# New home and earlier load for the final norm's gain row in the MoE tail

A Trainium2 kernel in raw Bass, reviewed for correctness before it was run.

## The reference

~~~python
import jax, jax.numpy as jnp
from jax import lax
import numpy as np
D_MODEL = 1024
BATCH = 1
SEQ = 512
DEPTH = 2
CHUNK = 64
HEAD_DIM = 64
A_HEADS = 8
A_LEFT_CHUNKS = 8
A_BAND = (A_LEFT_CHUNKS + 1) * CHUNK
REL_CLIP = 128
A_WIDTH = A_HEADS * HEAD_DIM
B_HEADS = 8
B_KV_HEADS = 2
B_WINDOW = 128
B_LEFT_CHUNKS = B_WINDOW // CHUNK - 1
B_BAND = (B_LEFT_CHUNKS + 1) * CHUNK
B_WIDTH = B_HEADS * HEAD_DIM
B_KV_WIDTH = B_KV_HEADS * HEAD_DIM
N_BRANCHES = 2
IN_COLS = 3 * A_WIDTH + B_WIDTH + 2 * B_KV_WIDTH + N_BRANCHES * D_MODEL
D_FF = 2816
N_EXPERTS = 8
TOP_K = 2
D_FF_EXPERT = 1408
N_DENSE = (DEPTH + 1) // 2
N_MOE = DEPTH // 2
EPS = 1e-6
NEG_INF = -1e30
kernel_name = "hybrid_chunk_relpos_swa_sink_moe"
def rmsnorm(x, g):
    xf = x.astype(jnp.float32)
    y = xf * lax.rsqrt(jnp.mean(xf * xf, axis=-1, keepdims=True) + EPS)
    return (y * g.astype(jnp.float32)).astype(x.dtype)
def band_gather(t, n_left):
    nc = t.shape[1]
    tp = jnp.pad(t, ((0, 0), (n_left, 0), (0, 0), (0, 0), (0, 0)))
    return jnp.concatenate([tp[:, i:i + nc] for i in range(n_left + 1)], axis=2)
def band_valid(nc, n_left, band):
    key_chunk = jnp.arange(nc)[:, None] + (jnp.arange(band) // CHUNK)[None, :] - n_left
    return key_chunk >= 0
def chunk_relpos_attention(q, k, v, rel_bias):
    b, s, h, d = q.shape
    nc = s // CHUNK
    qc = q.reshape(b, nc, CHUNK, h, d)
    kb = band_gather(k.reshape(b, nc, CHUNK, h, d), A_LEFT_CHUNKS)
    vb = band_gather(v.reshape(b, nc, CHUNK, h, d), A_LEFT_CHUNKS)
    scores = jnp.einsum('bnqhd,bnkhd->bnhqk', qc, kb,
                        preferred_element_type=jnp.float32) * (d ** -0.5)
    dist = jnp.arange(CHUNK)[:, None] + A_LEFT_CHUNKS * CHUNK - jnp.arange(A_BAND)[None, :]
    idx = jnp.clip(dist, -REL_CLIP, REL_CLIP) + REL_CLIP
    bias = rel_bias.astype(jnp.float32)[:, idx]
    valid = band_valid(nc, A_LEFT_CHUNKS, A_BAND)
    scores = jnp.where(valid[None, :, None, None, :], scores + bias[None, None], NEG_INF)
    probs = jax.nn.softmax(scores, axis=-1)
    out = jnp.einsum('bnhqk,bnkhd->bnqhd', probs.astype(v.dtype), vb)
    return out.reshape(b, s, h * d)
def swa_sink_alibi_attention(q, k, v, sinks):
    b, s, hq, d = q.shape
    hkv = k.shape[2]
    g = hq // hkv
    nc = s // CHUNK
    qc = q.reshape(b, nc, CHUNK, hkv, g, d)
    kb = band_gather(k.reshape(b, nc, CHUNK, hkv, d), B_LEFT_CHUNKS)
    vb = band_gather(v.reshape(b, nc, CHUNK, hkv, d), B_LEFT_CHUNKS)
    scores = jnp.einsum('bnqhgd,bnkhd->bnhgqk', qc, kb,
                        preferred_element_type=jnp.float32) * (d ** -0.5)
    slopes = jnp.exp2(-8.0 * jnp.arange(1, hq + 1, dtype=jnp.float32) / hq).reshape(hkv, g)
    dist = (jnp.arange(CHUNK)[:, None] + B_LEFT_CHUNKS * CHUNK
            - jnp.arange(B_BAND)[None, :]).astype(jnp.float32)
    alibi = -slopes[:, :, None, None] * jnp.abs(dist)[None, None]
    valid = band_valid(nc, B_LEFT_CHUNKS, B_BAND)
    scores = jnp.where(valid[None, :, None, None, None, :], scores + alibi[None, None], NEG_INF)
    sink = sinks.astype(jnp.float32).reshape(hkv, g)[None, None, :, :, None, None]
    m = jnp.maximum(jnp.max(scores, axis=-1, keepdims=True), sink)
    e = jnp.exp(scores - m)
    probs = e / (jnp.sum(e, axis=-1, keepdims=True) + jnp.exp(sink - m))
    out = jnp.einsum('bnhgqk,bnkhd->bnqhgd', probs.astype(v.dtype), vb)
    return out.reshape(b, s, hq * d)
def swiglu(h, w_gate, w_up, w_down):
    return (jax.nn.silu(h @ w_gate) * (h @ w_up)) @ w_down
def moe_swiglu(h, w_router, w_gate, w_up, w_down):
    logits = (h @ w_router).astype(jnp.float32)
    top_v, top_i = lax.top_k(logits, TOP_K)
    top_w = jax.nn.softmax(top_v, axis=-1)
    combine = jnp.sum(jax.nn.one_hot(top_i, N_EXPERTS, dtype=jnp.float32)
                      * top_w[..., None], axis=-2).astype(h.dtype)
    out = jnp.zeros_like(h)
    for e in range(N_EXPERTS):
        out = out + combine[..., e:e + 1] * swiglu(h, w_gate[e], w_up[e], w_down[e])
    return out
def mixer_block(h, w_in, b_gate, rel_bias, sinks, w_branch_a, w_branch_b, w_out):
    b, s, _ = h.shape
    proj = h @ w_in
    offs = [int(o) for o in np.cumsum([A_WIDTH, A_WIDTH, A_WIDTH, B_WIDTH, B_KV_WIDTH, B_KV_WIDTH])]
    qa, ka, va, qb, kb, vb, gate_logits = jnp.split(proj, offs, axis=-1)
    ya = chunk_relpos_attention(qa.reshape(b, s, A_HEADS, HEAD_DIM),
                                ka.reshape(b, s, A_HEADS, HEAD_DIM),
                                va.reshape(b, s, A_HEADS, HEAD_DIM), rel_bias)
    yb = swa_sink_alibi_attention(qb.reshape(b, s, B_HEADS, HEAD_DIM),
                                  kb.reshape(b, s, B_KV_HEADS, HEAD_DIM),
                                  vb.reshape(b, s, B_KV_HEADS, HEAD_DIM), sinks)
    gates = jax.nn.sigmoid(gate_logits.astype(jnp.float32) + b_gate.astype(jnp.float32))
    gates = gates.reshape(b, s, N_BRANCHES, D_MODEL).astype(h.dtype)
    merged = gates[:, :, 0] * (ya @ w_branch_a) + gates[:, :, 1] * (yb @ w_branch_b)
    return merged @ w_out
def setup_inputs(seed: int = 0) -> dict:
    key = jax.random.key(seed)
    ks = jax.random.split(key, 20)
    def nrm(k, shape, scale):
        return jax.random.normal(k, shape, jnp.float32) * scale
    return {
        "x": nrm(ks[0], (BATCH, SEQ, D_MODEL), 1.0),
        "norm_mix": 1.0 + nrm(ks[1], (DEPTH, D_MODEL), 0.05),
        "w_in": nrm(ks[2], (DEPTH, D_MODEL, IN_COLS), D_MODEL ** -0.5),
        "b_gate": nrm(ks[3], (DEPTH, N_BRANCHES * D_MODEL), 0.1),
        "rel_bias": nrm(ks[4], (DEPTH, A_HEADS, 2 * REL_CLIP + 1), 0.1),
        "sinks": nrm(ks[5], (DEPTH, B_HEADS), 0.5),
        "w_branch_a": nrm(ks[6], (DEPTH, A_WIDTH, D_MODEL), A_WIDTH ** -0.5),
        "w_branch_b": nrm(ks[7], (DEPTH, B_WIDTH, D_MODEL), B_WIDTH ** -0.5),
        "w_out": nrm(ks[8], (DEPTH, D_MODEL, D_MODEL), D_MODEL ** -0.5),
        "norm_ffn": 1.0 + nrm(ks[9], (DEPTH, D_MODEL), 0.05),
        "ffn_w_gate": nrm(ks[10], (N_DENSE, D_MODEL, D_FF), D_MODEL ** -0.5),
        "ffn_w_up": nrm(ks[11], (N_DENSE, D_MODEL, D_FF), D_MODEL ** -0.5),
        "ffn_w_down": nrm(ks[12], (N_DENSE, D_FF, D_MODEL), D_FF ** -0.5),
        "w_router": nrm(ks[13], (N_MOE, D_MODEL, N_EXPERTS), D_MODEL ** -0.5),
        "moe_w_gate": nrm(ks[14], (N_MOE, N_EXPERTS, D_MODEL, D_FF_EXPERT), D_MODEL ** -0.5),
        "moe_w_up": nrm(ks[15], (N_MOE, N_EXPERTS, D_MODEL, D_FF_EXPERT), D_MODEL ** -0.5),
        "moe_w_down": nrm(ks[16], (N_MOE, N_EXPERTS, D_FF_EXPERT, D_MODEL), D_FF_EXPERT ** -0.5),
        "norm_final": 1.0 + nrm(ks[17], (D_MODEL,), 0.05),
    }
def reference(x, norm_mix, w_in, b_gate, rel_bias, sinks, w_branch_a, w_branch_b, w_out,
              norm_ffn, ffn_w_gate, ffn_w_up, ffn_w_down, w_router, moe_w_gate, moe_w_up,
              moe_w_down, norm_final):
    for layer in range(DEPTH):
        h = rmsnorm(x, norm_mix[layer])
        x = x + mixer_block(h, w_in[layer], b_gate[layer], rel_bias[layer], sinks[layer],
                            w_branch_a[layer], w_branch_b[layer], w_out[layer])
        h = rmsnorm(x, norm_ffn[layer])
        j = layer // 2
        if layer % 2 == 0:
            x = x + swiglu(h, ffn_w_gate[j], ffn_w_up[j], ffn_w_down[j])
        else:
            x = x + moe_swiglu(h, w_router[j], moe_w_gate[j], moe_w_up[j], moe_w_down[j])
    return rmsnorm(x, norm_final)
_drawn_inputs = setup_inputs
def setup_inputs(seed=0):
    import zlib
    import numpy as np
    out = dict(_drawn_inputs(seed))
    spreads = {}
    factors = {'b_gate': 3.989, 'rel_bias': 2.921, 'sinks': 3.804}
    for name, (base, spread) in spreads.items():
        noise = np.random.default_rng([zlib.crc32(name.encode()), seed]).standard_normal(out[name].shape)
        drawn = base * np.exp(spread * noise) if base else spread * noise
        out[name] = __import__('jax').numpy.asarray(drawn.astype(out[name].dtype))
    for name, factor in factors.items():
        out[name] = (out[name] * factor).astype(out[name].dtype)
    return out
~~~

## The kernel before

This version failed with a data race:

~~~text
RaceCondition: Single-core race (core 0)
WRITE(gf_row) without proper synchronization with prior op READ(m_raw) which is DVE instruction #1579, but this WRITE is only synchronized with DVE instructions through #1578. The current op is SDMA packets on HWDGE queue of SP (qSPDynamicHW) engines 0,1,2,3,4,5,6,7,8,9,10,11,12,13,14,15 (#472 on engine 0).
Prior Instruction I-6681 : DVE TensorTensor wait:S[m_hi_ready]>=R[DVE_tmp_6678] out=[dt.float32r@m_lo_set:[[5120, 128], [1, 1024]]] in=[dt.float32@m_raw_set:[[7168, 128], [1, 1024]], dt.float32@m_hi_set:[[5120, 128], [1, 1024]]] op=AluOpType.subtract  update:S[m_lo_ready]++1
Current Instruction I-1015 :  SP DMACopy wait:S[moe_done]>=1 out=[dt.float32@gf_row_set:[[1024, 128], [1, 1024]]] in=[dt.float32@g_final_row_set:[[0, 128], [1, 1024]]] queue=qSPDynamicHW mode=Copy oob_is_err=True cce_op=AluOpType.bypass single_packet=False ant_dge_precooked=True  update:S[rows_in]+=16
~~~

Parts that the change does not touch are left out, as marked.

~~~python
from contextlib import ExitStack
import concourse.bass as bass
from concourse import mybir
F32 = mybir.dt.float32
F32R = mybir.dt.float32r
BF16 = mybir.dt.bfloat16
U32 = mybir.dt.uint32
I32 = mybir.dt.int32
ALU = mybir.AluOpType
ACT = mybir.ActivationFunctionType
AX = mybir.AxisListType
P = 128
D = 1024
T = 512
DEPTH = 2
KD = D // P
TT = T // P
HEADS = 8
HD = 64
D_FF = 2816
KF = D_FF // P
REL = 128
EPS = 1e-6
SCALE = HD ** -0.5
MASKED = -1e30
UNIT = 8 * P
RAW = 4
SPL = 2
N_PROJ, N_V, N_GATE, N_BR, N_OUT = 13, 5, 16, 8, 8
U_V = N_PROJ
U_GATE = U_V + N_V
U_BR = U_GATE + N_GATE
U_OUT = U_BR + N_BR
N_MIX = U_OUT + N_OUT
N_GU = 2 * KF
DOWN_TILES = (8, 8, 6)
N_DOWN = 3 * KD
N_FFN = N_GU + N_DOWN
MIX_START = (0, N_MIX + N_FFN)
FFN_START = N_MIX
STEPS = 2 * HEADS * TT
U_ROUTER = MIX_START[1] + N_MIX
EXPERTS = 8
D_FFE = 1408
KFE = D_FFE // P
CHUNKS = (4, 4, 3)
M_RAW, M_SPL = 7, 5
M_UNITS = 8 * len(CHUNKS) + KFE
SLOTS = 2
CAP = SLOTS * P
HALVES = T // CAP
LISTS = HALVES * EXPERTS * SLOTS
PAD_H, PAD_Y = T, 2 * T
def build_kernel(nc, xT, g_mix, w_in, b_gate, rel_ext, sinks, w_a, w_b, w_out, g_ffn, w_gu, w_down, w_router,
                 moe_gu, moe_down, g_ffn_row, g_final_row, out):
    ctx = ExitStack()
    with ctx:
        def sb(name, shape, dt=F32, where=ctx):
            return where.enter_context(nc.sbuf_tensor(name, shape, dt))
        def sem(name):
            return ctx.enter_context(nc.semaphore(name))
# ... lines 62 to 80 left out
        pT_hi = sb("pT_hi", [P, 2, T], F32R, attn)
        pT_lo = sb("pT_lo", [P, 2, T], F32R, attn)
        bias = sb("bias", [P, 2 * P], F32, attn)
        bias_hi = sb("bias_hi", [P, 2, 2 * P], F32R, attn)
        bias_lo = sb("bias_lo", [P, 2, 2 * P], F32R, attn)
        flip = sb("flip", [P, P], F32, attn)
        flip_r = sb("flip_r", [P, P], F32R, attn)
        far_hi = sb("far_hi", [P, DEPTH, HEADS], F32R, attn)
        far_lo = sb("far_lo", [P, DEPTH, HEADS], F32R, attn)
        alibi = sb("alibi", [P, 2 * P], F32, attn)
        far = sb("far", [P, DEPTH, HEADS], F32, attn)
        sink = sb("sink", [P, DEPTH, HEADS], F32, attn)
        nsink = sb("nsink", [P, DEPTH, HEADS], F32, attn)
        bg = sb("bg", [P, DEPTH, N_GATE], F32, attn)
        stat = sb("stat", [P, 6, 4], F32, attn)
        attn.close()
        ffn = ExitStack()
        a_hi = sb("a_hi", [P, KF, T], F32R, ffn)
        a_lo = sb("a_lo", [P, KF, T], F32R, ffn)
        silu = sb("silu", [P, 2, T], F32, ffn)
        act = sb("act", [P, 2, T], F32, ffn)
        ffn.close()
        routed = ExitStack()
        m_raw = sb("m_raw", [P, M_RAW, UNIT], F32, routed)
        m_hi = sb("m_hi", [P, M_SPL, UNIT], F32R, routed)
        m_lo = sb("m_lo", [P, M_SPL, UNIT], F32R, routed)
        x_rows = sb("x_rows", [P, TT, D], F32, routed)
        h_rows = sb("h_rows", [P, 2, D], F32, routed)
        g_row = sb("g_row", [P, D], F32, routed)
        rt = sb("rt", [P, 12, TT, EXPERTS], F32, routed)
        r1 = sb("r1", [P, 12, TT], F32, routed)
        picks = sb("picks", [P, TT, EXPERTS], BF16, routed)
        before = sb("before", [P, P], BF16, routed)
        all_ones = sb("all_ones", [P, P], BF16, routed)
        place = sb("place", [P, TT, 2], U32, routed)
        entry = sb("entry", [P, TT, 2, 2], U32, routed)
        lists = sb("lists", [P, LISTS, 2], U32, routed)
        counts = sb("counts", [P, EXPERTS], I32, routed)
        most = sb("most", [P, 1], I32, routed)
        routed.close()
        dense.close()
        expert = ExitStack()
        xg = sb("xg", [P, SLOTS, D], F32, expert)
        xt_hi = sb("xt_hi", [P, KD, SLOTS, P], F32R, expert)
        xt_lo = sb("xt_lo", [P, KD, SLOTS, P], F32R, expert)
        m_silu = sb("m_silu", [P, SLOTS, T], F32, expert)
        m_act = sb("m_act", [P, SLOTS, T], F32, expert)
        at_hi = sb("at_hi", [P, KFE, SLOTS, P], F32R, expert)
        at_lo = sb("at_lo", [P, KFE, SLOTS, P], F32R, expert)
        y_stage = sb("y_stage", [P, SLOTS, D], F32, expert)
        y_in = sb("y_in", [P, 2, 2, D], F32, expert)
        gf_row = sb("gf_row", [P, D], F32, expert)
        expert.close()
        logits_T = y_in[:, 0, 0, 0:T]
        h_dram = nc.dram_tensor("h_dram", [T + 1, D], F32, kind="Internal").ap()
        y_dram = nc.dram_tensor("y_dram", [2 * T, D], F32, kind="Internal").ap()
        list_dram = nc.dram_tensor("list_dram", [P * LISTS, 2], U32, kind="Internal").ap()
        ps = ctx.enter_context(nc.psum_tensor("ps", [P, 8, T], F32))
        S_BANK, T_BANK, O_BANK, SUM_BANK = 2, 4, 6, 7
        SQ_BANK, H32_BANK = 2, 4
        raw_full = [sem(f"raw_full{i}") for i in range(RAW)]
        hi_ready, lo_ready = sem("hi_ready"), sem("lo_ready")
        unit_done = sem("unit_done")
        small_in = sem("small_in")
        x_in = sem("x_in")
        consts = sem("consts")
        const_step = sem("const_step")
        drained_act, drained_dve = sem("drained_act"), sem("drained_dve")
        x_updated, squared, summed = sem("x_updated"), sem("squared"), sem("summed")
        sum_bcast, rms_base, rms_ready = sem("sum_bcast"), sem("rms_base"), sem("rms_ready")
        h32_ready, h_hi_ready, h_lo_ready = sem("h32_ready"), sem("h_hi_ready"), sem("h_lo_ready")
        kq_hi_ready = sem("kq_hi_ready")
        vT_copied, vT_turned, v_hi_ready, v_lo_ready = sem("vT_copied"), sem("vT_turned"), sem("v_hi_ready"), sem("v_lo_ready")
        bias_in, bias_masked, bias_hi_ready, bias_lo_ready = sem("bias_in"), sem("bias_masked"), sem("bias_hi_ready"), sem("bias_lo_ready")
        far_hi_ready, flip_ready = sem("far_hi_ready"), sem("flip_ready")
        scores_ready, max_ready, nmax_ready = sem("scores_ready"), sem("max_ready"), sem("nmax_ready")
        sink_exp, exp_ready, denom, rcp_ready, probs_ready = sem("sink_exp"), sem("exp_ready"), sem("denom"), sem("rcp_ready"), sem("probs_ready")
        pT_ready, pT_hi_ready, pT_lo_ready, pv_done = sem("pT_ready"), sem("pT_hi_ready"), sem("pT_lo_ready"), sem("pv_done")
        y_hi_ready, y_lo_ready = sem("y_hi_ready"), sem("y_lo_ready")
        gated, merged32, merged_hi, merged_lo = sem("gated"), sem("merged32"), sem("merged_hi"), sem("merged_lo")
        silu_ready, act_ready, a_hi_ready, a_lo_ready = sem("silu_ready"), sem("act_ready"), sem("a_hi_ready"), sem("a_lo_ready")
        out_sent = sem("out_sent")
        m_full = [sem(f"m_full{i}") for i in range(M_RAW)]
        m_hi_ready, m_lo_ready, m_done = sem("m_hi_ready"), sem("m_lo_ready"), sem("m_done")
        rinv_turned, rinv_ready = sem("rinv_turned"), sem("rinv_ready")
        x_turned, x_copied = sem("x_turned"), sem("x_copied")
        logits_ready, logits_turned = sem("logits_ready"), sem("logits_turned")
        gap_ready, gap_exp = sem("gap_ready"), sem("gap_exp")
        route_consts, route_step, picks_ready, ranks_ready = sem("route_consts"), sem("route_step"), sem("picks_ready"), sem("ranks_ready")
        pads_sent, places_ready, entries_sent, lists_in, counts_ready = sem("pads_sent"), sem("places_ready"), sem("entries_sent"), sem("lists_in"), sem("counts_ready")
        pool_step = sem("pool_step")
        rows_in, h_row_ready = sem("rows_in"), sem("h_row_ready")
        h_row_sent = [sem("h_row_sent0"), sem("h_row_sent1")]
        xg_in = [sem("xg_in0"), sem("xg_in1")]
        xt_turned, xt_hi_ready, xt_lo_ready = sem("xt_turned"), sem("xt_hi_ready"), sem("xt_lo_ready")
        m_silu_ready, m_act_ready = sem("m_silu_ready"), sem("m_act_ready")
        at_turned, at_hi_ready, at_lo_ready = sem("at_turned"), sem("at_hi_ready"), sem("at_lo_ready")
        y_copied = sem("y_copied")
        y_sent = [sem("y_sent0"), sem("y_sent1")]
        stage_free = sem("stage_free")
        moe_done = sem("moe_done")
        y_back = [sem("y_back0"), sem("y_back1")]
        mixed, mix_step, sq_ready, root_ready, inv_ready, out_ready = sem("mixed"), sem("mix_step"), sem("sq_ready"), sem("root_ready"), sem("inv_ready"), sem("out_ready")
        N_SMALL = 7
        def expert_units():
            for c, nb in enumerate(CHUNKS):
# ... lines 187 to 191 left out
        UNITS = list(expert_units())
        assert len(UNITS) == M_UNITS and M_UNITS % M_RAW == 0 and M_UNITS % M_SPL == 0
        CHUNK_END = {c: {w: max(u for u, x in enumerate(UNITS) if x[0] == w and x[1] == c) for w in ("gate", "up")}
                     for c in range(len(CHUNKS))}
        Y_BANKS = (6, 2)
        DOWN0 = M_UNITS - KFE
        TURN_LAST, TURN_X = DOWN0 + 1, (DOWN0 + 3, DOWN0 + 6)
        TURNED_AT = {CHUNK_END[0]["up"] + 1: 0, CHUNK_END[1]["up"] + 1: 1, TURN_LAST: 2}
        N_SEC = EXPERTS
# ... lines 201 to 211 left out
        GATES_AT = {4 * g: g for g in range(N_GATE)}
        NORMS = 2 * DEPTH
        block = ctx.enter_context(nc.Block())
        @block.sync
        def _(sp):
            for k in range(KD):
                sp.dma_start(xs[:, k, :], xT[:, k, :]).then_inc(x_in, 16)
            sp.dma_start(gains[:, 0:DEPTH, :], g_mix).then_inc(small_in, 16)
            sp.dma_start(gains[:, DEPTH:2 * DEPTH, :], g_ffn).then_inc(small_in, 16)
            sp.dma_start(bg[:], b_gate).then_inc(small_in, 16)
            for layer in range(DEPTH):
                sp.dma_start(sink[:, layer, :], bass.AP(tensor=sinks.tensor, offset=layer * HEADS, ap=[[0, P], [1, HEADS]])).then_inc(small_in, 16)
                sp.dma_start(far[:, layer, :], bass.AP(tensor=rel_ext.tensor, offset=layer * HEADS * 384,
                                                       ap=[[0, P], [384, HEADS]]), allow_slow_non_contiguous=True).then_inc(small_in, 16)
            def load(n, src):
                if n >= RAW:
                    sp.wait_ge(lo_ready, n - RAW + 1)
                sp.dma_start(raw[:, n % RAW, 0:src.shape[1]], src).then_inc(raw_full[n % RAW], 16)
            for layer in range(DEPTH):
                n = MIX_START[layer]
                for u in range(U_BR):
                    load(n + u, w_in[layer, u])
                for i in range(N_BR // 2):
                    load(n + U_BR + 2 * i, w_a[layer, i])
                    load(n + U_BR + 2 * i + 1, w_b[layer, i])
                for u in range(N_OUT):
                    load(n + U_OUT + u, w_out[layer, u])
                if layer == 0:
                    for u in range(N_GU):
                        load(FFN_START + u, w_gu[u])
                    for u in range(N_DOWN):
                        c = 8 * (u % 3) * P
                        load(FFN_START + N_GU + u, w_down[u // 3, :, c:c + DOWN_TILES[u % 3] * P])
            load(U_ROUTER, w_router)
            sp.wait_ge(x_updated, 3 * KD)
            sp.dma_start(g_row[:], bass.AP(tensor=g_ffn_row.tensor, offset=0, ap=[[0, P], [1, D]])).then_inc(rows_in, 16)
            def expert_unit(e, u):
                what, c, j, cols = UNITS[u % M_UNITS]
                src = moe_down if what == "down" else moe_gu[c]
                row = j if what == "down" else 4 * (what == "up") + j
                sp.dma_start(m_raw[:, u % M_RAW, 0:cols], src[bass.ds(e, 1), row, :, :].rearrange("e p c -> p (e c)")
                             ).then_inc(m_full[u % M_RAW], 16)
            for u in range(M_RAW):
                expert_unit(0, u)
            def weights(first):
                with sp.Fori(0, N_SEC) as i:
                    following = (i + 1) % EXPERTS
                    for u in range(M_UNITS):
                        sp.wait_ge(m_lo_ready, i * M_UNITS + (first * M_UNITS + u + 1))
                        expert_unit(i if u + M_RAW < M_UNITS else following, u + M_RAW)
            weights(0)
            sp.wait_ge(counts_ready, 1)
            with sp.If(sp.value_load(most[0:1, 0:1], min_val=0, max_val=T) > CAP):
                weights(N_SEC)
            sp.wait_ge(moe_done, 1)
            sp.dma_start(gf_row[:], bass.AP(tensor=g_final_row.tensor, offset=0, ap=[[0, P], [1, D]])).then_inc(rows_in, 16)
            for t in range(TT):
                if t >= 2:
                    sp.wait_ge(mixed, t - 1)
                sp.dma_start(y_in[:, t % 2, :, :], y_dram[2 * t * P:2 * (t + 1) * P, :].rearrange("(p c) d -> p c d", c=2)
                             ).then_inc(y_back[t % 2], 16)
            for t in range(TT):
                sp.wait_ge(out_ready, t + 1)
                sp.dma_start(out[t * P:(t + 1) * P, :], x_rows[:, t, :]).then_inc(out_sent, 16)
            sp.wait_ge(out_sent, 16 * TT)
        @block.gpsimd
        def _(pool):
            pool.memset(ident[:], 0.0).then_inc(const_step, 1)
            pool.memset(ones[:], 1.0 / D).then_inc(consts, 1)
            pool.wait_ge(const_step, 1)
            pool.affine_select(out=ident[:], in_=ident[:], compare_op=ALU.not_equal, fill=1.0, base=0,
                               pattern=[[-1, P]], channel_multiplier=1).then_inc(consts, 1)
            pool.memset(flip[:], 0.0).then_inc(const_step, 1)
            pool.wait_ge(const_step, 2)
            pool.affine_select(out=flip[:], in_=flip[:], compare_op=ALU.not_equal, fill=1.0, base=1 - P,
                               pattern=[[1, P]], channel_multiplier=1).then_inc(consts, 1)
            pool.iota(alibi[:], [[-1, 2 * P]], base=2 * P - 1, channel_multiplier=-1,
                      allow_small_or_imprecise_dtypes=True).then_inc(const_step, 1)
            pool.wait_ge(const_step, 3)
            pool.memset(alibi[0:HD, 0:2 * HD], -MASKED).then_inc(const_step, 1)
            pool.wait_ge(const_step, 4)
            pool.memset(alibi[HD:P, 0:HD], -MASKED).then_inc(const_step, 1)
            pool.wait_ge(const_step, 5)
            pool.memset(alibi[HD:P, 3 * HD:4 * HD], -MASKED).then_inc(const_step, 1)
            pool.wait_ge(const_step, 6)
            pool.sem_inc(consts, 1)
            for i in range(DEPTH * HEADS):
                if i:
                    pool.wait_ge(bias_lo_ready, i)
                pool.dma_start(bias[:], bass.AP(tensor=rel_ext.tensor, offset=i * 384, ap=[[1, P], [1, 2 * P]])).then_inc(bias_in, 16)
                pool.wait_ge(bias_in, 16 * (i + 1))
                pool.memset(bias[HD:P, 3 * HD:4 * HD], MASKED).then_inc(bias_masked, 1)
            steps = [0]
            def one(ins):
                steps[0] += 1
                ins.then_inc(pool_step, 1)
                pool.wait_ge(pool_step, steps[0])
            pool.wait_ge(bias_masked, DEPTH * HEADS)
            pool.wait_ge(x_updated, 3 * KD)
            one(pool.memset(lists[:, :, 0], PAD_H))
            one(pool.memset(lists[:, :, 1], PAD_Y))
            pool.dma_start(list_dram.rearrange("(p c) i -> p (c i)", p=P), lists[:].rearrange("p c i -> p (c i)")
                           ).then_inc(pads_sent, 16)
            one(pool.memset(all_ones[:], 1.0))
            one(pool.memset(before[:], 1.0))
            one(pool.affine_select(out=before[:], in_=before[:], compare_op=ALU.is_gt, fill=0.0, base=0,
                                   pattern=[[1, P]], channel_multiplier=-1))
# ... lines 319 to 326 left out
            pool.sem_inc(route_consts, 1)
            one(pool.memset(h_rows[0:1, 0, :], 0.0))
            pool.dma_start(h_dram[T:T + 1, :], h_rows[0:1, 0, :]).then_inc(h_row_sent[0], 16)
            pool.wait_ge(h_row_sent[0], 16)
            pool.sem_inc(route_consts, 1)
            pool.wait_ge(pads_sent, 16)
            pool.wait_ge(places_ready, 1)
            for t in range(TT):
                for c in range(2):
                    pool.indirect_dma_start(out=list_dram, out_offset=bass.IndirectOffsetOnAxis(ap=place[:, t, c:c + 1], axis=0),
                                            in_=entry[:, t, c, :], in_offset=None).then_inc(entries_sent, 16)
            for t in range(TT):
                pool.wait_ge(h_row_ready, t + 1)
                pool.dma_start(h_dram[t * P:(t + 1) * P, :], h_rows[:, t % 2, :]).then_inc(h_row_sent[t % 2], 16)
            pool.wait_ge(entries_sent, 16 * 2 * TT)
            pool.dma_start(lists[:].rearrange("p c i -> p (c i)"), list_dram.rearrange("(p c) i -> p (c i)", p=P)
                           ).then_inc(lists_in, 16)
            pool.wait_ge(lists_in, 16)
            pool.wait_ge(h_row_sent[0], 16 * 3)
            pool.wait_ge(h_row_sent[1], 16 * 2)
            def gather(p):
                for sl in range(SLOTS):
                    pool.indirect_dma_start(out=xg[:, sl, :], out_offset=None, in_=h_dram,
                                            in_offset=bass.IndirectOffsetOnAxis(ap=lists[:, SLOTS * p + sl, 0:1], axis=0)
                                            ).then_inc(xg_in[sl], 16)
            def moves(first):
                for p in range(first, first + N_SEC):
# ... lines 354 to 361 left out
                    for sl in range(SLOTS):
                        pool.wait_ge(y_copied, SLOTS * p + SLOTS + sl + 1)
                        pool.indirect_dma_start(out=y_dram, out_offset=bass.IndirectOffsetOnAxis(ap=lists[:, SLOTS * p + sl, 1:2], axis=0),
                                                in_=y_stage[:, sl, :], in_offset=None, bounds_check=2 * T - 1,
                                                oob_is_err=False).then_inc(y_sent[sl], 16)
# ... lines 367 to 379 left out
        def _(act_):
            A = act_
# ... lines 382 to 417 left out
            for layer in range(DEPTH):
# ... lines 419 to 445 left out
                for tick in range(STEPS + 4):
# ... lines 447 to 471 left out
                    if tick >= 7 and (tick - 7) % 4 == 0:
                        hh = (tick - 7) // 4
                        H = layer * 2 * HEADS + hh
# ... lines 475 to 582 left out
        def _(V):
# ... lines 584 to 598 left out
            def rms(j, gi):
# ... lines 600 to 602 left out
                for k in range(KD + 1):
                    i = j * KD + k
                    if k < KD:
                        if k >= 2:
                            V.wait_ge(h_lo_ready, i - 1)
                        V.scalar_tensor_tensor(out=ps[:, H32_BANK + i % 2, :], in0=xs[:, k, :],
                                               scalar=gains[:, gi, k:k + 1], in1=norm[:],
                                               op0=ALU.mult, op1=ALU.mult).then_inc(h32_ready, 1)
                    if k >= 1:
                        V.wait_ge(h_hi_ready, i)
                        lo_of(h_lo[:, k - 1, :], ps[:, H32_BANK + (i - 1) % 2, :], h_hi[:, k - 1, :]).then_inc(h_lo_ready, 1)
            V.wait_ge(small_in, 16 * N_SMALL)
            V.memset(eps[:], EPS)
            V.tensor_scalar(bg[:], bg[:], 0.5, None, ALU.mult)
            V.tensor_scalar(nsink[:], sink[:], -1.0, None, ALU.mult).then_inc(consts, 1)
            V.wait_ge(consts, 5)
            V.scalar_tensor_tensor(out=alibi[:], in0=alibi[:], scalar=-1.0, in1=alibi[:], op0=ALU.mult,
                                   op1=ALU.max).then_inc(consts, 1)
            V.wait_ge(consts, 6)
# ... lines 622 to 627 left out
            for layer in range(DEPTH):
# ... lines 629 to 631 left out
                for u in range(N_PROJ):
# ... lines 633 to 635 left out
                    V.scalar_tensor_tensor(out=kq_lo[:, u, :], in0=ps[:, n % 2, :], scalar=SCALE if 4 <= u < 12 else 1.0,
                                           in1=kq_hi[:, u, :].bitcast(F32), op0=ALU.mult,
                                           op1=ALU.subtract).then_inc(drained_dve, 1)
                for u in range(N_V + 1):
# ... lines 640 to 647 left out
                def bias_split(hh):
                    if hh < HEADS:
                        H = layer * 2 * HEADS + hh
# ... lines 651 to 653 left out
                for tick in range(STEPS + 4):
# ... lines 655 to 665 left out
                    if 1 <= tick < STEPS + 1:
# ... lines 667 to 675 left out
                        V.wait_ge(rcp_ready, s + 1)
                        V.tensor_scalar(t[:, 0:nk], t[:, 0:nk], stat[:, 5, c:c + 1], None, ALU.mult).then_inc(probs_ready, 1)
                    if 2 <= tick < STEPS + 2:
                        s, st = layer * STEPS + tick - 2, step(tick - 2)
# ... lines 680 to 686 left out
                    if tick >= 7 and (tick - 7) % 4 == 0:
                        hh = (tick - 7) // 4
                        H = layer * 2 * HEADS + hh
# ... lines 690 to 694 left out
                for i in range(N_BR // 2):
# ... lines 696 to 700 left out
                    for mm in range(2):
# ... lines 702 to 705 left out
                        V.scalar_tensor_tensor(out=probs[:, 1, :], in0=gates[:, 2 * (2 * i + mm) + 1, :], scalar=1.0,
                                               in1=ps[:, zb + mm, :], op0=ALU.add, op1=ALU.mult)
                        V.scalar_tensor_tensor(out=probs[:, 0, :], in0=gates[:, 2 * (2 * i + mm), :], scalar=1.0,
                                               in1=ps[:, za + mm, :], op0=ALU.add, op1=ALU.mult).then_inc(gated, 1)
                        V.wait_ge(gated, m + 1)
                        V.tensor_tensor(probs[:, 0, :], probs[:, 0, :], probs[:, 1, :], ALU.add).then_inc(merged32, 1)
                        V.wait_ge(merged_hi, m + 1)
                        V.scalar_tensor_tensor(out=h_lo[:, 2 * i + mm, :], in0=probs[:, 0, :], scalar=0.5,
                                               in1=h_hi[:, 2 * i + mm, :].bitcast(F32), op0=ALU.mult,
                                               op1=ALU.subtract).then_inc(merged_lo, 1)
                last = n0 + N_MIX
# ... lines 717 to 724 left out
                if layer == 0:
                    for u in range(N_GU):
# ... lines 727 to 729 left out
                        if u % 2 == 1:
                            V.wait_ge(silu_ready, f + 1)
                            V.wait_ge(unit_done, n + 1)
                            if f >= 2:
                                V.wait_ge(a_lo_ready, f - 1)
                            V.tensor_tensor(act[:, f % 2, :], silu[:, f % 2, :], ps[:, n % 2, :], ALU.mult).then_inc(act_ready, 1)
                            V.wait_ge(a_hi_ready, f + 1)
                            lo_of(a_lo[:, f, :], act[:, f % 2, :], a_hi[:, f, :]).then_inc(a_lo_ready, 1)
# ... lines 738 to 763 left out
            def largest(values, chosen, top):
                link(V.tensor_reduce(top, values, AX.X, ALU.max))
                link(V.tensor_tensor(hit, values, each(top), ALU.is_equal))
                link(V.tensor_tensor(key, hit, rank8, ALU.mult))
                link(V.tensor_reduce(r1[:, 6, :], key, AX.X, ALU.max))
                link(V.tensor_tensor(chosen, key, each(r1[:, 6, :]), ALU.is_equal))
            largest(lg, first_, r1[:, 0, :])
            link(V.scalar_tensor_tensor(out=rest, in0=first_, scalar=-3.0e38, in1=lg, op0=ALU.mult, op1=ALU.add))
            largest(rest, second, r1[:, 1, :])
            V.tensor_tensor(picks[:], first_, second, ALU.add).then_inc(picks_ready, 1)
            V.tensor_tensor(r1[:, 2, :], r1[:, 1, :], r1[:, 0, :], ALU.subtract).then_inc(gap_ready, 1)
            V.wait_ge(ranks_ready, 1)
            link(V.tensor_copy(posn, ps[:, 3, 0:TT * EXPERTS].rearrange("p (t e) -> p t e", e=EXPERTS)))
            link(V.scalar_tensor_tensor(out=dest, in0=posn, scalar=float(LISTS), in1=twice_e, op0=ALU.mult, op1=ALU.add))
            for edge, add in ((P, 1), (2 * P, SLOTS * EXPERTS - 1), (3 * P, 1)):
                link(V.tensor_scalar(step_, posn, float(edge), float(add - LISTS * P), ALU.is_ge, ALU.mult))
                link(V.tensor_tensor(dest, dest, step_, ALU.add))
            for c, chosen in enumerate((first_, second)):
                link(V.tensor_tensor(key, dest, chosen, ALU.mult))
                link(V.tensor_reduce(r1[:, 10 + c, :], key, AX.X, ALU.add))
                link(V.tensor_copy(place[:, :, c], r1[:, 10 + c, :]))
# ... lines 785 to 790 left out
            link(V.reciprocal(r1[:, 4, :], r1[:, 2, :]))
            link(V.tensor_tensor(r1[:, 5, :], r1[:, 4, :], r1[:, 3, :], ALU.mult))
            V.wait_ge(rows_in, 16)
            V.wait_ge(route_consts, 2)
            for t in range(TT):
                V.wait_ge(x_copied, t + 1)
                if t >= 2:
                    V.wait_ge(h_row_sent[t % 2], 16 * (2 if t % 2 == 0 else 1))
                V.scalar_tensor_tensor(out=h_rows[:, t % 2, :], in0=x_rows[:, t, :], scalar=r1[:, 7, t:t + 1], in1=g_row[:],
                                       op0=ALU.mult, op1=ALU.mult).then_inc(h_row_ready, 1)
            def expert_lo(done, u):
                cols = UNITS[u % M_UNITS][3]
                V.wait_ge(m_hi_ready, done + (u + 1))
                V.tensor_tensor(m_lo[:, u % M_SPL, 0:cols], m_raw[:, u % M_RAW, 0:cols],
                                m_hi[:, u % M_SPL, 0:cols].bitcast(F32), ALU.subtract).then_inc(m_lo_ready, 1)
            def turned_x(done, sl):
                for hb in range(2):
                    k = slice(4 * hb, 4 * hb + 4)
                    V.wait_ge(xt_hi_ready, done + (2 * sl + hb + 1))
                    lo_of(xt_lo[:, k, sl, :], ps[:, hb, :].rearrange("p (k c) -> p k c", c=P),
                          xt_hi[:, k, sl, :]).then_inc(xt_lo_ready, 1)
            for u in range(M_SPL):
                expert_lo(0, u)
            turned_x(0, 0)
            turned_x(0, 1)
            def passes(first):
                with V.Fori(0, N_SEC) as i:
                    for u in range(M_UNITS):
                        for c in range(len(CHUNKS)):
                            if u == CHUNK_END[c]["up"]:
                                w = CHUNKS[c] * P
                                V.wait_ge(m_done, i * M_UNITS + (first * M_UNITS + u + 1))
                                for sl in range(SLOTS):
                                    V.wait_ge(m_silu_ready, i * 6 + (6 * first + SLOTS + 2 * c + sl + 1))
                                    V.wait_ge(at_turned, i * 6 + (6 * first + 2 * c + sl + 1))
                                    V.tensor_tensor(m_act[:, sl, 0:w], m_silu[:, sl, 0:w], ps[:, 2 + sl, 0:w],
                                                    ALU.mult).then_inc(m_act_ready, 1)
                        expert_lo(i * M_UNITS + first * M_UNITS, u + M_SPL)
                        if u in TURNED_AT:
                            c = TURNED_AT[u]
                            nb = CHUNKS[c]
                            for sl in range(SLOTS):
                                V.wait_ge(at_hi_ready, i * 6 + (6 * first + 2 * c + sl + 1))
                                lo_of(at_lo[:, 4 * c:4 * c + nb, sl, :], ps[:, 4 + sl, 0:nb * P].rearrange("p (k c) -> p k c", c=P),
                                      at_hi[:, 4 * c:4 * c + nb, sl, :]).then_inc(at_lo_ready, 1)
                        if u in TURN_X:
                            turned_x(i * 4 + 4 * (first + 1), TURN_X.index(u))
            passes(0)
            with V.If(V.value_load(most[0:1, 0:1], min_val=0, max_val=T) > CAP):
                passes(N_SEC)
            V.wait_ge(rows_in, 32)
            for t in range(TT + 1):
                if t < TT:
                    V.wait_ge(y_back[t % 2], 16 * (t // 2 + 1))
                    V.scalar_tensor_tensor(out=x_rows[:, t, :], in0=y_in[:, t % 2, 0, :], scalar=r1[:, 4, t:t + 1],
                                           in1=x_rows[:, t, :], op0=ALU.mult, op1=ALU.add).then_inc(mix_step, 1)
                    V.wait_ge(mix_step, t + 1)
                    V.scalar_tensor_tensor(out=x_rows[:, t, :], in0=y_in[:, t % 2, 1, :], scalar=r1[:, 5, t:t + 1],
                                           in1=x_rows[:, t, :], op0=ALU.mult, op1=ALU.add).then_inc(mixed, 1)
                if t >= 1:
                    V.wait_ge(root_ready, t)
                    V.reciprocal(r1[:, 6, t - 1:t], r1[:, 9, t - 1:t]).then_inc(inv_ready, 1)
                    V.wait_ge(inv_ready, t)
                    V.scalar_tensor_tensor(out=x_rows[:, t - 1, :], in0=x_rows[:, t - 1, :], scalar=r1[:, 6, t - 1:t],
                                           in1=gf_row[:], op0=ALU.mult, op1=ALU.mult).then_inc(out_ready, 1)
        @block.tensor
        def _(E):
            def unit_ready(n):
                E.wait_ge(lo_ready, n + 1)
            def tile_products(n, i, bank, hi, lo, first, final):
                wh, wl = w_hi[:, n % SPL, i * P:(i + 1) * P], w_lo[:, n % SPL, i * P:(i + 1) * P]
                E.matmul(ps[:, bank, :], wh, hi, start=first, stop=False)
                E.matmul(ps[:, bank, :], wh, lo, start=False, stop=False)
                return E.matmul(ps[:, bank, :], wl, hi, start=False, stop=final)
            def mean_square(j):
                E.wait_ge(summed, (j + 1) * KD)
                E.matmul(ps[:, SUM_BANK, :], ones[:], norm[:], start=True, stop=True).then_inc(sum_bcast, 1)
            def x_unit(n, bank, k0=0, k1=KD, first_of=None):
                unit_ready(n)
                for k in range(k0, k1):
                    mm = tile_products(n, k, bank, h_hi[:, k, :], h_lo[:, k, :], k == 0, k == KD - 1)
                return mm
            def turn_v(layer, u):
                i = layer * N_V + u
                E.wait_ge(vT_copied, i + 1)
                if i >= 2:
                    E.wait_ge(v_lo_ready, i - 1)
                for t in range(TT):
                    tr = E.transpose(ps[:, T_BANK + i % 2, t * P:(t + 1) * P], probs[:, i % 2, t * P:(t + 1) * P], ident[:])
                tr.then_inc(vT_turned, 1)
            E.wait_ge(consts, 6)
            E.wait_ge(flip_ready, 1)
            E.wait_ge(far_hi_ready, 2)
            mean_square(0)
            for layer in range(DEPTH):
                n0 = MIX_START[layer]
                norm_i = 2 * layer
                dve0 = layer * N_PROJ
                for u in range(N_PROJ):
                    n = n0 + u
                    if u >= 2:
                        E.wait_ge(drained_dve, dve0 + u - 1)
                    unit_ready(n)
                    for k in range(KD):
                        if u == 0:
                            E.wait_ge(h_lo_ready, norm_i * KD + k + 1)
                        mm = tile_products(n, k, n % 2, h_hi[:, k, :], h_lo[:, k, :], k == 0, k == KD - 1)
                    mm.then_inc(unit_done, 1)
                for u in range(N_V + 1):
                    n = n0 + U_V + u
                    if u < N_V:
                        if u < 2:
                            E.wait_ge(drained_dve, dve0 + N_PROJ - 1 + u)
                        else:
                            E.wait_ge(vT_copied, layer * N_V + u - 1)
                        x_unit(n, n % 2).then_inc(unit_done, 1)
# ... lines 907 to 910 left out
                for tick in range(STEPS + 3):
# ... lines 912 to 932 left out
                    if tick < STEPS:
                        s, st = layer * STEPS + tick, step(tick)
                        r, k0, nk, qb = st["rows"], st["k0"], st["nk"], st["qb"]
                        H = layer * 2 * HEADS + st["hh"]
# ... lines 937 to 1073 left out
            def passes(first, always_both):
                with E.Fori(0, N_SEC) as i:
# ... lines 1076 to 1127 left out
                    else:
                        with E.If(E.value_load(counts[0:1, bass.ds(i, 1)], min_val=0, max_val=T) > P):
                            pass_of(SLOTS)
                        with E.Else():
# ... lines 1132 to 1135 left out
def host_layout(i):
# ... lines 1137 to 1163 left out
    return dict(
# ... lines 1165 to 1172 left out
        moe_down=f(np.asarray(i["moe_w_down"])[0].reshape(8, 11, 128, 1024)),
        g_ffn_row=f(np.asarray(i["norm_ffn"])[1:2]), g_final_row=f(np.asarray(i["norm_final"])[None]),
    )
_OUT = (T, D)
def kernel(**inputs):
# ... lines 1178 to 1183 left out
    ap = {n: nc.dram_tensor(n, a.shape, _mybir.dt.from_np(a.dtype), kind="ExternalInput").ap() for n, a in arrays.items()}
    out = nc.dram_tensor("out", _OUT, F32, kind="ExternalOutput").ap()
    moe_gu = (ap.pop("moe_g01"), ap.pop("moe_g2"))
    build_kernel(nc, moe_gu=(moe_gu[0][0], moe_gu[0][1], moe_gu[1]), out=out, **ap)
    r = _run(nc, [arrays], core_ids=[0])
    return _np.asarray(r.results[0]["out"]).reshape(1, *_OUT)
~~~

## The change

The final RMSNorm gain row, broadcast to all partitions, stops having its own tile at the end of the expert region, whose bytes reach into the streamed expert weights. It becomes a view of slot 0 of `h_rows`, which is free once the normalised rows have gone to DRAM. The sync engine waits for those row stores, then loads the gain after the first sweep of expert weights instead of after `moe_done`. The load then overlaps the last expert's work, and the expert region shrinks by 4 KiB per partition.

~~~diff
--- before.py
+++ after.py
@@ -128,11 +128,11 @@
         at_hi = sb("at_hi", [P, KFE, SLOTS, P], F32R, expert)
         at_lo = sb("at_lo", [P, KFE, SLOTS, P], F32R, expert)
         y_stage = sb("y_stage", [P, SLOTS, D], F32, expert)
         y_in = sb("y_in", [P, 2, 2, D], F32, expert)
-        gf_row = sb("gf_row", [P, D], F32, expert)
         expert.close()
         logits_T = y_in[:, 0, 0, 0:T]
+        gf_row = h_rows[:, 0, :]
         h_dram = nc.dram_tensor("h_dram", [T + 1, D], F32, kind="Internal").ap()
         y_dram = nc.dram_tensor("y_dram", [2 * T, D], F32, kind="Internal").ap()
         list_dram = nc.dram_tensor("list_dram", [P * LISTS, 2], U32, kind="Internal").ap()
         ps = ctx.enter_context(nc.psum_tensor("ps", [P, 8, T], F32))
@@ -259,13 +259,14 @@
                     for u in range(M_UNITS):
                         sp.wait_ge(m_lo_ready, i * M_UNITS + (first * M_UNITS + u + 1))
                         expert_unit(i if u + M_RAW < M_UNITS else following, u + M_RAW)
             weights(0)
+            sp.wait_ge(h_row_sent[0], 16 * 3)
+            sp.dma_start(gf_row, bass.AP(tensor=g_final_row.tensor, offset=0, ap=[[0, P], [1, D]])).then_inc(rows_in, 16)
             sp.wait_ge(counts_ready, 1)
             with sp.If(sp.value_load(most[0:1, 0:1], min_val=0, max_val=T) > CAP):
                 weights(N_SEC)
             sp.wait_ge(moe_done, 1)
-            sp.dma_start(gf_row[:], bass.AP(tensor=g_final_row.tensor, offset=0, ap=[[0, P], [1, D]])).then_inc(rows_in, 16)
             for t in range(TT):
                 if t >= 2:
                     sp.wait_ge(mixed, t - 1)
                 sp.dma_start(y_in[:, t % 2, :, :], y_dram[2 * t * P:2 * (t + 1) * P, :].rearrange("(p c) d -> p c d", c=2)
@@ -851,9 +852,9 @@
                     V.wait_ge(root_ready, t)
                     V.reciprocal(r1[:, 6, t - 1:t], r1[:, 9, t - 1:t]).then_inc(inv_ready, 1)
                     V.wait_ge(inv_ready, t)
                     V.scalar_tensor_tensor(out=x_rows[:, t - 1, :], in0=x_rows[:, t - 1, :], scalar=r1[:, 6, t - 1:t],
-                                           in1=gf_row[:], op0=ALU.mult, op1=ALU.mult).then_inc(out_ready, 1)
+                                           in1=gf_row, op0=ALU.mult, op1=ALU.mult).then_inc(out_ready, 1)
         @block.tensor
         def _(E):
             def unit_ready(n):
                 E.wait_ge(lo_ready, n + 1)
~~~

## The check

The check is the build for the chip, then a run in the instruction-level simulator with its race detector on. The run must end, and the outputs must be finite and agree with the reference within bounds. The ways it can end:

A. it passes
B. a data race: two accesses to the same memory (SBUF, PSUM or DRAM) that nothing orders, a PSUM bank conflict among them
C. a semaphore race: a wait that different increments can meet, or an increment or clear that is not ordered with a wait and can change what the wait sees
D. deadlock or hang: instructions wait on each other for ever, whether the build finds the cycle, the simulator stops, or the run times out
E. NaN or inf turns up in an output or on the way
F. wrong values: finite, but they differ from the reference by more than the check allows
G. a read of memory that was never written or still holds another tile's data, or an access out of bounds
H. the build refuses the kernel: no space, an operand or instruction that the hardware rules do not allow, or a check of the builder such as low-precision accumulation
I. the chip stops the program with an error

## The review, before the run

**The reported race.** The sync engine's last wait in `weights(0)` is `m_lo_ready >= 280`. DVE runs five subtractions past that, from `expert_lo(..., u + M_SPL)` at u = 30..34. The first is unit 35, which reads `m_raw` slot 0. It directly follows unit 34's subtraction at u = 29, which matches "#1579" against "through #1578". The old `gf_row` therefore shared bytes with `m_raw` slot 0. The new row lies in `h_rows`, in the same stack as `m_raw` and disjoint from it.

**Does `y_in` have the same overlap?** It is loaded by the same queue after `moe_done`. Expert sizes in KiB per partition are xg 8, xt 8+8, m_silu 4, m_act 4, at 11+11, y_stage 8 and y_in 16. So `y_in` spans 62..78 and the old `gf_row` spanned 78..82. A slot-0 collision puts the start of `m_raw` between 74 and 82. The likely dense tiles are raw 16, w 8+8, xs 16 and h 16+16, about 80 in all, so `y_in` ends below `m_raw`. The declarations are left out, so this is inference, though the adjacent instruction numbers support it.

**`h_rows[:, 0, :]` before the new write.** Its users in the shown code are these:
- Pool's memset of one row, closed by `one(...)`.
- The pad-row store, which adds 16 to `h_row_sent[0]`.
- DVE's writes for t = 0 and t = 2.
- Pool's stores of those two rows, which add 16 each.

The total is 48. `sp.wait_ge(h_row_sent[0], 16 * 3)` needs all of it, so every store has completed. Each store follows `pool.wait_ge(h_row_ready, t + 1)`, so DVE's writes are ordered before the load as well. Slot 1 is not touched. Older attention and FFN tenants of these bytes were already ordered before DVE's own slot-0 writes, and that order carries through to the sync engine.

**`h_rows[:, 0, :]` after the new write.** The row gathers read `h_dram`, not `h_rows`. The only shown reader is the final `scalar_tensor_tensor`, behind `V.wait_ge(rows_in, 32)`. Nothing shown writes slot 0 again.

**`rows_in`.** The first load gives 16 and the second gives 32. Could the second satisfy `V.wait_ge(rows_in, 16)`? No. It is issued only after the t = 2 row store, which needs DVE's product, which comes after that wait. The 32 wait needs both loads.

**Hang.** The new wait follows `weights(0)`. That loop ends only when DVE reaches unit 34 of the last expert, and the passes depend on gathers Pool issues after its own wait for 48. The semaphore is full by then. The overflow branch neither resets it nor uses `h_rows` in the shown code.

**Shapes and rules.** `gf_row` is [128, 1024] with row step 2048. It is used as a plain access pattern, like `logits_T`. The source is the same zero-step broadcast as `g_row`. Both SBUF inputs of the DVE operation start at partition 0, so the different-quadrant hazard in the Trainium skill's VectorE page does not arise. SBUF use does not grow.

**The tail.** `y_in` slot reuse is held by `mixed >= t - 1`. `y_back` counts are 16 and 32 per slot. The in-place norm waits for `root_ready`, and output stores wait for `out_ready`. The arithmetic is unchanged.

**Least trusted place.** ScalarE's final square and root code is not shown. If the elementwise result of its square is dumped into `h_rows[:, t % 2, :]`, it would overwrite the gain row without order. The other `h_rows` users are visible and ScalarE has other free scratch, such as `y_stage`, `xg` or PSUM, so this stays a small risk. The rest of the tail was not reached in the failing run either.

Chances: A 85%, B 8%, C 1%, D 1%, E 1%, F 2%, G 1%, H 1%, I 0%.

Forecast: A

## The result

The version passed the check.

## Why

The failed run names the old fault: a write of `gf_row` against a DVE read of `m_raw` that nothing ordered. `m_raw` is the first tile of the `routed` stack, and the old tile sat at the end of the `expert` region, whose bytes reached into `m_raw`, so the two shared bytes.

**Why the old waits did not cover it.** M_UNITS is 8*3 + 11 = 35. The sync engine's last wait in `weights(0)` comes at i = 7, u = 34 and asks for `m_lo_ready` of 280. DVE does five subtractions before its loop, so it makes the 280th in the trip i = 7, u = 29. The trips u = 30 to 34 make five more, and the first of these reads `m_raw` slot 35 % 7 = 0. The sync engine did not wait for those before the old load, unless the overflow branch ran its second sweep, which ends five subtractions short in the same way. The old load's other wait, `moe_done`, did not cover that read either, as the report shows. The report's adjacent numbers, #1579 and #1578, fit this count.

**Why the new place is free of it.** `gf_row = h_rows[:, 0, :]` lies in the same stack as `m_raw`, so the two have different bytes. The five late subtractions still run unordered with the load, but no longer touch what it writes.

**Who used slot 0 before.** The pad row's store and the stores for t = 0 and t = 2 each add 16 to `h_row_sent[0]`. `sp.wait_ge(h_row_sent[0], 16 * 3)` asks for the full sum, so no partial mix of increments can meet it. DVE's writes come earlier still, because Pool waits for `h_row_ready` before each row store. The position after `weights(0)` probably gives the same order through the gathers, but that chain passes through omitted lines. The explicit wait makes the order visible where it is needed.

**Who reads it after.** The last DVE product stands behind `V.wait_ge(rows_in, 32)`. Had that wait been for 16, the `g_row` load alone would have met it, and that wait would have shown nothing about the gain. The wait for 16 cannot be met by increments of the gain load. That load is issued only after the t = 2 row was stored, which needs a product that DVE makes after its wait for 16.

**No cycle.** In code order the new sync-engine wait follows the whole first weight sweep. Pool waits for the same 48 before it issues any gather, and, in the lines shown, needs nothing that the sync engine issues later. Nothing shown lowers the count.

**`y_in`.** Its loads follow the old gain load in the sync engine's order, so the earlier report says nothing about them. They kept their place after `moe_done`, and this run reports no race on them.

**What is not settled.** Two things changed together: the place of the row and the time of its load. Moving the row alone, with the load left after `moe_done`, should also remove the reported overlap, but was not run. Nothing shown says whether the `most > CAP` branch was taken, so the second weight sweep with the gain already in `h_rows` may not have been exercised. ScalarE's tail code is not printed; the pass shows only that it did not disturb the gain row in this run.

## On a chip

No run on a chip is shown. The two loads on `rows_in` would be unsafe there if both were in flight: the Trainium skill's page "DMA: Bandwidth & Descriptors" warns that early completions of one DMA can fill the count meant for another. The code never lets them overlap, so that hazard is closed by the code rather than by the simulator; timing, and the overflow branch on other inputs, stay open.

## The review in hindsight

The forecast was right. The deciding step was the count from the error back to the loop: five subtractions past the last `m_lo_ready` wait, the first of them on `m_raw` slot 0. That explained why a move to bytes disjoint from `m_raw` removes the reported overlap. The count of 48 on `h_row_sent[0]` and the two levels of `rows_in` then closed the new tenancy as far as the lines shown go.

The weakest step was `y_in`, where the sizes of dense tiles whose declarations are left out were estimated. The review's own figures left it open: with `m_raw` starting between 74 and 82 KiB and `y_in` ending at 78, an overlap was still possible. The review called this inference, and the pass settled it for this run. The ScalarE scratch was named as the least trusted place and gave no trouble; its lines were not available to check.

## What to carry to other kernels

When a tile is placed over bytes that a prefetching loop uses, compare the last semaphore count the writer waits for with how far the reader runs past it: a consumer that works several units ahead keeps reading after the producer's last wait. When a buffer is given a second use as another tile's home, wait for the full sum of every earlier DMA on its semaphore, check that every earlier engine access to those bytes is also ordered before the new write, and check that the new reader's threshold counts the new load. If two DMAs share a semaphore and some wait asks for less than their sum, show that the second cannot be issued before the first has completed or the wait for the first has passed.
